# A change to a kernel

A Trainium2 kernel in raw Bass. Each change is traced through the code before it is run; then its result is given, and at the end why.

## The inputs

From the reference program:

~~~python
D_MODEL = 1024
BATCH = 1
SEQ = 256
DEPTH = 2
GRID_W = 64
CTX_LEN = 256
EPS = 1e-6
ROPE_BASE = 10000.0
QBLOCK = 128
N_MOD = 6
MLA_HEADS = 4
MLA_Q_RANK = 256
MLA_KV_RANK = 128
MLA_NOPE = 64
MLA_ROPE = 32
MLA_V = 64
MLA_SCALE = (MLA_NOPE + MLA_ROPE) ** -0.5
SWA_HEADS = 4
SWA_KV_HEADS = 2
SWA_HEAD_DIM = 64
SWA_WINDOW = 128
SWA_SCALE = SWA_HEAD_DIM ** -0.5
DIFF_HEADS = 4
DIFF_QK = 32
DIFF_V = 64
DIFF_SCALE = DIFF_QK ** -0.5
POOL_WINDOWS = (2, 4, 8, 16)
POOL_GROUP = 64
MIX_A = MLA_HEADS * MLA_V
MIX_B = SWA_HEADS * SWA_HEAD_DIM
MIX_C = DIFF_HEADS * DIFF_V
MIX_D = len(POOL_WINDOWS) * POOL_GROUP
D_MIX = MIX_A + MIX_B + MIX_C + MIX_D
IN_SIZES = (MLA_Q_RANK, MLA_KV_RANK, MLA_ROPE,
            SWA_HEADS * SWA_HEAD_DIM, SWA_KV_HEADS * SWA_HEAD_DIM, SWA_KV_HEADS * SWA_HEAD_DIM,
            2 * DIFF_HEADS * DIFF_QK, 2 * DIFF_HEADS * DIFF_QK, DIFF_HEADS * DIFF_V,
            MIX_D)
D_IN = sum(IN_SIZES)
N_EXPERT_GROUPS = 4
D_EXPERT = 512
def setup_inputs(seed: int = 0) -> dict:
    key = jax.random.key(seed)
    ks = jax.random.split(key, 24)
    f32 = jnp.float32
    def nrm(k, shape, scale):
        return jax.random.normal(k, shape, f32) * scale
    return {
        "x": nrm(ks[0], (BATCH, SEQ, D_MODEL), 1.0),
        "c": nrm(ks[1], (BATCH, D_MODEL), 1.0),
        "ctx": nrm(ks[2], (BATCH, CTX_LEN, D_MODEL), 1.0),
        "c_ctx": nrm(ks[3], (D_MODEL,), 1.0),
        "ada_w": nrm(ks[4], (DEPTH, D_MODEL, N_MOD * D_MODEL), 0.5 * D_MODEL ** -0.5),
        "ada_b": nrm(ks[5], (DEPTH, N_MOD * D_MODEL), 0.02),
        "norm_g": 1.0 + nrm(ks[6], (DEPTH, 4, D_MODEL), 0.05),
        "w_in": nrm(ks[7], (DEPTH, D_MODEL, D_IN), D_MODEL ** -0.5),
        "mla_q_gain": 1.0 + nrm(ks[8], (DEPTH, MLA_Q_RANK), 0.05),
        "mla_kv_gain": 1.0 + nrm(ks[9], (DEPTH, MLA_KV_RANK), 0.05),
        "mla_w_uq": nrm(ks[10], (DEPTH, MLA_Q_RANK, MLA_HEADS * (MLA_NOPE + MLA_ROPE)), MLA_Q_RANK ** -0.5),
        "mla_w_ukv": nrm(ks[11], (DEPTH, MLA_KV_RANK, MLA_HEADS * (MLA_NOPE + MLA_V)), MLA_KV_RANK ** -0.5),
        "swa_sink": nrm(ks[12], (DEPTH, SWA_HEADS), 0.5),
        "diff_lambda": nrm(ks[13], (DEPTH, 4, DIFF_QK), 0.1),
        "diff_subln": 1.0 + nrm(ks[14], (DEPTH, DIFF_V), 0.05),
        "pool_w": nrm(ks[15], (DEPTH, len(POOL_WINDOWS), POOL_GROUP, POOL_GROUP), POOL_GROUP ** -0.5),
        "pool_scale": 1.0 + nrm(ks[16], (DEPTH, MIX_D), 0.1),
        "w_out": nrm(ks[17], (DEPTH, D_MIX, D_MODEL), D_MIX ** -0.5),
        "router_gw": nrm(ks[18], (DEPTH, D_MODEL, N_EXPERT_GROUPS), D_MODEL ** -0.5),
        "router_gb": nrm(ks[19], (DEPTH, N_EXPERT_GROUPS), 0.01),
        "router_ew": nrm(ks[20], (DEPTH, D_MODEL, N_EXPERTS), D_MODEL ** -0.5),
        "router_eb": nrm(ks[21], (DEPTH, N_EXPERTS), 0.01),
        "exp_w_gu": nrm(ks[22], (DEPTH, N_EXPERTS, D_MODEL, 2 * D_EXPERT), D_MODEL ** -0.5),
        "exp_w_down": nrm(ks[23], (DEPTH, N_EXPERTS, D_EXPERT, D_MODEL), D_EXPERT ** -0.5),
    }
def setup_inputs(seed=0):
    import zlib
    import numpy as np
    out = dict(_drawn_inputs(seed))
    spreads = {}
    factors = {'mla_kv_gain': 8.0,
     'swa_sink': 64.0,
     'router_gb': 3.499,
     'diff_subln': 5.161,
     'router_eb': 5.585}
    for name, (base, spread) in spreads.items():
        noise = np.random.default_rng([zlib.crc32(name.encode()), seed]).standard_normal(out[name].shape)
        drawn = base * np.exp(spread * noise) if base else spread * noise
        out[name] = jnp.asarray(drawn.astype(out[name].dtype))
    for name, factor in factors.items():
        out[name] = (out[name] * factor).astype(out[name].dtype)
    return out
~~~

## The kernel

This version passes the check below. Parts that the changes do not touch are left out, as marked.

~~~python
import concourse.bass as bass
from concourse import mybir
from contextlib import ExitStack
import numpy as np
F32 = mybir.dt.float32
BF16 = mybir.dt.bfloat16
I32 = mybir.dt.int32
ALU = mybir.AluOpType
ACT = mybir.ActivationFunctionType
AX = mybir.AxisListType
ds = bass.ds
P = 128
D = 1024
KD = D // P
SEQ = 256
NTOK = 512
DEPTH = 2
# ... lines 18 to 25 left out
DIFF_QK = 32
DIFF_SCALE = DIFF_QK ** -0.5
N_EXP, N_GRP, PER_GRP, F_EXP = 16, 4, 4, 512
BLK = 32
MORE = NTOK // BLK - 1
QUADS = P // BLK
MAXBLK = (2 * NTOK + N_EXP * (BLK - 1)) // BLK
COLS = MAXBLK + 3
# ... lines 34 to 39 left out
CST = {}
def constants():
    cols, parts = 0, []
    def put(name, a):
        nonlocal cols
        full = np.zeros((P, a.shape[1]), np.float32)
        full[:a.shape[0]] = a
        CST[name] = (cols, cols + a.shape[1])
        cols += a.shape[1]
        parts.append(full)
# ... lines 50 to 58 left out
        row = np.repeat(np.arange(rows), GRID_W).astype(np.float32)
# ... lines 60 to 86 left out
    put("earlier", np.tile((np.arange(4)[None, :] < np.arange(4)[:, None]).reshape(1, 16), (P, 1)))
    for layer, tiles in ((0, 4), (1, 2)):
        put(f"within{layer}", np.tile(np.arange(16 * tiles) % tiles > 0, (P, 1)))
    put("count", np.tile(np.arange(64), (P, 1)))
    put("quad", np.arange(P)[:, None] // BLK)
    for layer, tiles in ((0, 4), (1, 2)):
        put(f"token{layer}", QUADS * np.tile(np.arange(P)[:, None] + P * np.arange(tiles)[None], (1, 2)))
    half = (np.arange(P) // DIFF_QK) % 2
# ... lines 95 to 100 stand in the diff
    def __init__(self, nc, ctx, known):
        self.nc, self.ctx, self.known = nc, ctx, known
        self.sems, self.count, self.where, self.bank_of = {}, {}, {}, {}
    def sem(self, name):
        if name not in self.sems:
            self.sems[name] = self.ctx.enter_context(self.nc.semaphore(name))
        return self.sems[name]
    def mark(self, family, *keys, by=1):
        self.count[family] = self.count.get(family, 0) + by
        for key in keys:
            assert key not in self.where, key
            self.where[key] = (family, self.count[family])
        return self.sem(family), by
    def name(self, family, key):
        self.where[key] = (family, self.count[family])
    def at(self, *key):
        if self.known is None:
            return self.sem("unknown"), 1
        family, n = self.known.where[key]
        return self.sem(family), n
    def bank(self, *job):
        return (self.known or self).bank_of.get(job, 0)
def hybrid_block(nc, A, out, known=None):
    ctx = ExitStack()
    with ctx:
        M = Marks(nc, ctx, known)
        mark, at, sem = M.mark, M.at, M.sem
        def sb(name, shape, dt=F32):
            return ctx.enter_context(nc.sbuf_tensor(name, shape, dt))
        def scratch(name, shape, dt=F32):
            return nc.dram_tensor(name, shape, dt, kind="Internal").ap()
        h_rows = [scratch(f"h_rows{L}", (NTOK if L == 0 else SEQ, D)) for L in range(DEPTH)]
# ... lines 133 to 138 stand in the diff
        x_tok = sb("x_tok", [P, 4, D])
        hT = sb("hT", [P, KD, NTOK])
        R1 = sb("R1", [P, 4 * D])
        rows = R1[:, :].rearrange("p (t d) -> p t d", t=4)
        mixT = hT
        spare_w = sb("spare_w", [P, 4 * D])
        def part(region, lo, n, s=None, **kw):
            a = region[:, lo:lo + n]
            return a.rearrange(s, **kw) if s else a
# ... lines 148 to 171 left out
        gate3_row = [part(W[0], s * D, D) for s in range(2)]
        ya = [part(R1 if i < 2 else spare_w, i % 2 * 2 * D, D) for i in range(4)]
        yb = [part(R1 if i < 2 else spare_w, (i % 2 * 2 + 1) * D, D) for i in range(4)]
        lat = sb("lat", [P, 4 * NTOK])
# ... lines 176 to 178 left out
        y_sb = [part(lat, i * 256, 256) for i in range(2)]
# ... lines 180 to 194 left out
        cst = sb("cst", [P, CST["loaded"][1]])
# ... lines 196 to 223 left out
        st = sb("st", [P, 8, 8])
# ... lines 225 to 233 left out
        rs = sb("rs", [P, 40, 4])
        r4 = sb("r4", [P, 2, 4, 4])
        vals = sb("vals", [P, 2, 64])
        spos = sb("spos", [P, 8], I32)
        spos_t = sb("spos_t", [P, 2, 8], I32)
        spos_f = sb("spos_f", [P, 2, 8])
# ... lines 240 to 247 stand in the diff
        T_NB, T_START, T_CUM, T_TOTAL = 0, 16, 32, 48
        psum = ctx.enter_context(nc.psum_tensor("psum", [P, 8, 512], F32))
        RING, B_SUM, B_ADA = range(6), 6, 7
        def C(name, rows_=P):
            a, b = CST[name]
            return cst[0:rows_, a:b]
        ident = C("ident")
        inv_count = C("inv_count").rearrange("p (j t) -> p j t", j=2)
# ... lines 256 to 261 left out
        def tiles(L):
            return q_tokens(L) // P
# ... lines 264 to 282 left out
        for L in range(DEPTH):
# ... lines 284 to 334 left out
        def _(pe):
            last_read = {}
# ... lines 337 to 342 left out
            def take(*job, banks=RING):
                bank = min(banks, key=lambda x: taken.get(x, -1))
                reuse(bank, ("read",) + job)
                M.bank_of[job] = bank
                return psum[:, bank, :]
# ... lines 348 to 374 left out
                def tile(name, w, t, lo, hi):
                    col, _ = TILES[name]
                    m, p0 = (MLA_ROPE, MLA_NOPE) if name == "kr" else (P, 0)
                    for k in range(KD):
                        if name in ("cq0", "ckv"):
                            for s in range(lo // SEQ, hi // SEQ):
                                pe.wait_ge(*at("h", L, s, k))
                        if name in ("bq0", "bq1"):
                            for b in range(2):
                                c0 = b * P + int(name[2]) * 64
                                mm = nc.tensor.matmul(t[64 * b:64 * b + 64, lo:hi], w[:, k, c0:c0 + 64], hT[:, k, lo:hi],
                                                      start=(k == 0), stop=(k == KD - 1), skip_group_check=True)
                        else:
                            mm = nc.tensor.matmul(t[p0:p0 + m, lo:hi], w[:, k, col:col + m], hT[:, k, lo:hi],
                                                  start=(k == 0), stop=(k == KD - 1))
                    return mm
# ... lines 391 to 397 left out
                            tile(name, w, take(name, L), 0, SEQ).then_inc(*mark(S, ("filled", name, L)))
# ... lines 399 to 543 left out
                        nc.tensor.transpose(t[0:64, 0:P], row_src[:, :], ident).then_inc(*mark(S, ("filled", "rowT", L)))
# ... lines 545 to 590 left out
            def out_diff(L, tt):
                pe.wait_ge(*at("mixT", L, tt))
                for half in range(2):
# ... lines 594 to 598 left out
                    mm.then_inc(*mark(f"pe_out{L}", ("filled", "ot", L, tt, half), *used))
            def turn_out(L, tt):
                for half in range(2):
                    pe.wait_ge(*at("x", L, 1, tt, half))
# ... lines 603 to 606 left out
                    mm.then_inc(*mark(f"pe_out{L}", ("filled", "xt", L, tt, half)))
            def logits(L, tt):
# ... lines 609 to 613 left out
                mm.then_inc(*mark(f"pe_out{L}", ("filled", "lg", L, tt)))
# ... lines 615 to 632 left out
            def route(L):
                S, nt = f"pe_route{L}", q_tokens(L) // P
                pe.wait_ge(*at("chosen", L))
                t = take("rk", L)
                n = 16 * nt
                nc.tensor.matmul(t[:, 0:n], C("before"), chosen[:, 0:n], start=True, stop=False)
                nc.tensor.matmul(t[:, 0:n], ones[:, :], prefix[:, 0:n], start=False, stop=True)
                nc.tensor.matmul(t[:, n:n + 16], ones[:, :], prefix[:, 0:n].rearrange("p (e t) -> p e t", t=nt)[:, :, nt - 1], start=True, stop=True)\
                    .then_inc(*mark(S, ("filled", "rk", L)))
                pe.wait_ge(*at("slot_hot", L))
# ... lines 643 to 657 stand in the diff
                    pe.wait_ge(x_ready, g + 1)
                    for k in range(KD):
                        w = w_gu[place][k // 4]
                        if landed is not None and k % 4 == 0:
                            pe.wait_ge(sem(f"w_{('lo', 'hi')[k // 4]}{place}"), landed)
                            pe.sem_inc(sem("pe_hold"), 1)
                        for j in range(QUADS):
                            mm = nc.tensor.matmul(gu_ps[BLK * j:BLK * j + BLK, 0:256], xgT[:, k, :], w[:, k % 4, j, :, :],
# ... lines 666 to 669 left out
                def down(g, place):
                    pe.wait_ge(y_copied, g + 1)
                    pe.sem_inc(sem("pe_hold"), 1)
                    pe.wait_ge(actT_ready, g + 1)
                    for b in range(4):
                        for j in range(QUADS):
                            mm = nc.tensor.matmul(y_ps[BLK * j:BLK * j + BLK, 0:256], actT[:, b, :], w_dn[place][:, b, j * 256:(j + 1) * 256],
                                                  start=(b == 0), stop=(b == 3), skip_group_check=True)
                    mm.then_inc(y_done, 1)
                pe.wait_ge(*at("tab", L))
                def expert(triple, place, first=False):
                    before = L * uses(place)
                    n_blocks = pe.value_load(tabs[L][0:1, ds(triple * 3 + (T_NB + place), 1)], min_val=1, max_val=MORE + 1)
                    start = pe.value_load(tabs[L][0:1, ds(triple * 3 + (T_START + place), 1)], min_val=0, max_val=MAXBLK)
                    landed = (triple + (before + 1)) * 16
# ... lines 685 to 696 stand in the diff
                    for place in range(3):
                        expert(triple, place)
                expert(N_EXP // 3, 0)
                total = pe.value_load(tabs[L][0:1, T_TOTAL:T_TOTAL + 1], min_val=N_EXP, max_val=MAXBLK)
# ... lines 701 to 706 stand in the diff
                for kk in range(KD // 2):
                    t = take("yT", L, s, kk)
                    for i in range(2):
                        k = 2 * kk + i
                        for tt in range(2):
                            mm = nc.tensor.transpose(t[:, (2 * i + tt) * P:(2 * i + tt + 1) * P],
                                                     yb[2 * s + tt][:, k * P:(k + 1) * P], ident)
                    mm.then_inc(*mark(S, ("filled", "yT", L, s, kk)))
            S0 = "pe_start"
            pe.wait_ge(*at("soon"))
            for tt in range(4):
                pe.wait_ge(*at("xs", 0, tt))
            for k in range(KD):
# ... lines 720 to 722 left out
                mm.then_inc(*mark(S0, ("filled", "x0", k)))
# ... lines 724 to 728 left out
            nc.tensor.transpose(t[:, P:P + 96], bias_rows[0:96, :], ident[0:96, 0:96])\
                .then_inc(*mark(S0 + "_vec", ("filled", "vec")))
# ... lines 731 to 734 left out
            for L in range(DEPTH):
                if L:
                    pe.wait_ge(*at("banks_out", L - 1))
                    turn_combined("pe_comb", L, 0)
                project(L)
                latent_projections(L)
                mix(L)
# ... lines 742 to 747 stand in the diff
        @block.scalar
        def _(act):
            a = nc.scalar.activation
            squared = {}
            def square(S, tag, k, src, n, buf):
# ... lines 753 to 755 left out
                a(sq[buf][:, 0:n], src, ACT.Square).then_inc(*mark(S, ("sq", tag, k)))
            def finish_rstd(S, tag, last, span, width, free, bank=B_SUM):
# ... lines 758 to 764 left out
                a(rstd[:, lo:hi], rstd[:, lo:hi], ACT.Exp, scale=-0.5).then_inc(*mark(S, ("rstd", tag)))
            def norm_stats(L, tt, junk):
                S = f"act_norm{L}{tt}"
                a(junk, x_tok[:, tt, :], ACT.Square, accum_out=rs[:, 26, tt:tt + 1]).then_inc(*mark(S, ("x_sq", L, tt)))
                act.wait_ge(*at("x_sq", L, tt))
                a(rs[:, 28, tt:tt + 1], rs[:, 26, tt:tt + 1], ACT.Ln, scale=1.0 / D, bias=C("eps")).then_inc(*mark(S, ("x_ln", L, tt)))
                act.wait_ge(*at("x_ln", L, tt))
                a(rs[:, 29, tt:tt + 1], rs[:, 28, tt:tt + 1], ACT.Exp, scale=-0.5).then_inc(*mark(S, ("x_rstd", L, tt)))
            def half_stats(S, key, col, tt, src, between=None):
                c = [rs[:, col + i, tt:tt + 1] for i in range(5)]
                a(rstd[:, :], src(0), ACT.Square, accum_out=c[0]).then_inc(*mark(S, (key, "sq", 0)))
# ... lines 776 to 778 left out
                a(c[1], c[0], ACT.Identity, scale=1.0 / D, bias=C("eps")).then_inc(*mark(S, (key, "part")))
                a(rstd[:, :], src(1), ACT.Square, accum_out=c[2]).then_inc(*mark(S, (key, "sq", 1)))
                act.wait_ge(*at(key, "sq", 1))
                a(c[3], c[2], ACT.Ln, scale=1.0 / D, bias=c[1]).then_inc(*mark(S, (key, "ln")))
                act.wait_ge(*at(key, "ln"))
                a(c[4], c[3], ACT.Exp, scale=-0.5).then_inc(*mark(S, (key, "rstd")))
            def modulate_combined(L, s):
                S = f"act_mod{L}{s}"
                act.wait_ge(*at("amp", L, 0))
                for kk in range(KD // 2):
                    src = read(act, "yT", L, s, kk)
                    for i in range(2):
                        k = 2 * kk + i
                        a(hT[:, k, s * SEQ:(s + 1) * SEQ], src[:, i * SEQ:(i + 1) * SEQ], ACT.Identity,
                          scale=amp[L][:, 0, k, s:s + 1], bias=mod[L][:, k, s:s + 1])\
                            .then_inc(*mark(S, ("h", L, s, k), *([("read", "yT", L, s, kk)] if i else [])))
            def copy(S, dst, job, n=NTOK, lo=0, hi=P, scale=1.0, keys=()):
                src = read(act, *job)[lo:hi, 0:n]
                a(dst, src, ACT.Copy, scale=scale).then_inc(*mark(S, ("read", *job), *keys))
# ... lines 798 to 839 left out
            def mix(L):
# ... lines 841 to 843 left out
                def softmax(u):
# ... lines 845 to 852 left out
                    for v in range(2 if kind == "diff" else 1):
                        if v == 1 and U[u - 1][0] == "diff":
                            act.wait_ge(*at("prob", L, u - 1))
                        a((prob[u % (AHEAD + 1)] if v == 0 else prob2)[:, 0:nk], read(act, "s", L, u, v)[:, 0:nk], ACT.Exp,
                          bias=s_[:, v:v + 1], accum_out=s_[:, 2 + v:3 + v])\
# ... lines 858 to 861 left out
                def probs_out(u):
# ... lines 863 to 865 left out
                    if u >= 2:
                        act.wait_ge(*at("filled", "o", L, u - 2))
# ... lines 868 to 891 left out
            def diff_rstd(L, q):
                S = f"act_mix{L}"
                act.wait_ge(*at("dsum", L, q))
                a(dstat[:, q, 4:8], dstat[:, q, 0:4], ACT.Ln, scale=1.0 / 64, bias=C("eps")).then_inc(*mark(S, ("dln", L, q)))
                act.wait_ge(*at("dln", L, q))
                a(dstat[:, q, 8:12], dstat[:, q, 4:8], ACT.Exp, scale=-0.5).then_inc(*mark(S, ("drstd", L, q)))
            def merge_diff(L, q):
                src = read(act, "mT", L, "diff", q)[:, 0:2 * P].rearrange("p (j c) -> p j c", j=2)
                a(mixT[:, 4:6, q * P:(q + 1) * P], src, ACT.Copy).then_inc(*mark(f"act_mix{L}", ("read", "mT", L, "diff", q), ("mixT", L, q)))
            def project_out(L):
# ... lines 902 to 904 left out
                def x_half(tt):
                    def src(half):
                        act.wait_ge(*at("x", L, 1, tt, half))
                        return x_tok[:, tt, half * 512:half * 512 + 512]
                    return src
                def evict(tt):
                    src = read(act, "xt", L, tt, 0).rearrange("p (k t) -> p k t", k=4)
                    a(hT[:, 0:4, tt * P:(tt + 1) * P], src, ACT.Copy).then_inc(*mark(S, ("read", "xt", L, tt, 0), ("xT", L, tt, 0)))
# ... lines 913 to 924 left out
                    else:
                        half_stats(S, ("x2", L, tt), 32, tt, x_half(tt), lambda: evict(n - 1))
            def route(L):
                S, nt = f"act_route{L}", tiles(L)
                act.wait_ge(*at("g_shift", L))
# ... lines 930 to 935 stand in the diff
                def silu(g):
                    act.wait_ge(gu_done, g + 1)
# ... lines 938 to 943 stand in the diff
                    for j in range(QUADS):
                        act.dma_start(y_rows[ds(n * BLK - BLK, BLK), j * 256:(j + 1) * 256], y_sb[par][BLK * j:BLK * j + BLK, :])\
# ... lines 946 to 953 stand in the diff
                silu(1)
                y_out(1, 0)
                with act.Fori(1, (total + 1) >> 1) as pair:
                    for par in range(2):
                        g = pair * 2 + par
                        silu(g)
                        y_out(g, 1 - par)
                with act.If((total & 1) < 1):
                    y_out(total, 1)
                act.sem_inc(sem("hold_act"), 1)
            def combine(L):
                S, nt = f"act_comb{L}", tiles(L)
                def y_stats(tt):
                    act.wait_ge(*at("y_sum", L, tt))
                    a(yb[tt], ya[tt], ACT.Square, accum_out=rs[:, 20, tt:tt + 1]).then_inc(*mark(S, ("y_sq", L, tt)))
                    act.wait_ge(*at("y_sq", L, tt))
# ... lines 970 to 975 stand in the diff
                    if L == 0:
                        for tt in (2 * s, 2 * s + 1):
                            act.wait_ge(*at("x", L, 2, tt))
                            norm_stats(1, tt, ya[tt])
                        modulate_combined(1, s)
            act.preload_act_table_set(LN_EXP)
            with nc.allow_non_contiguous_dma(reason="small vectors"):
                act.dma_start(c_sb[:, 0, :], A["c"].rearrange("o (p k) -> p (o k)", p=P)).then_inc(*mark("dma_c", by=16))
                act.dma_start(c_sb[:, 1, :], A["c_ctx"].rearrange("(p k) -> p k", p=P)).then_inc(*mark("dma_c", ("c",), by=16))
                lo, hi = CST["soon"]
                act.dma_start(cst[:, lo:hi], A["constants"][:, lo:hi]).then_inc(*mark("dma_soon", ("soon",), by=16))
                for i, (lo, src) in enumerate([
# ... lines 988 to 991 left out
                    act.dma_start(vec_rows[lo:lo + src.shape[0], :], src).then_inc(*mark("dma_vec", by=16))
                act.dma_start(bias_rows[0:96, :], A["ada_b"].rearrange("l (m p) -> (l m) p", p=P))\
                    .then_inc(*mark("dma_vec", ("vec_rows",), by=16))
            def rest_of_loads():
                with nc.allow_non_contiguous_dma(reason="small vectors"):
                    _, lo = CST["soon"]
                    act.wait_ge(*at("staged", item_no[("in", 0, 0)]))
                    act.dma_start(cst[:, lo:], A["constants"][:, lo:CST["loaded"][1]]).then_inc(*mark("dma_const", ("const",), by=16))
                    small_weights(act, 0, "dma_small0")
                    for L in range(DEPTH):
                        for dst, src in ((rt_b[:, L, 0:4], A["router_gb"][L]), (rt_b[:, L, 4:20], A["router_eb"][L]),
# ... lines 1003 to 1005 left out
                            act.dma_start(dst, src.partition_broadcast(P)).then_inc(*mark("dma_rows", by=16))
                        M.name("dma_rows", ("rows", L))
            act.wait_ge(*at("c"))
            a(c_t[:, :, :], c_sb[:, :, :], ACT.Exp, scale=-1.0).then_inc(*mark("act_start", ("c_exp",)))
# ... lines 1010 to 1020 left out
            for L in range(DEPTH):
# ... lines 1022 to 1025 left out
                if L == 0:
                    act.wait_ge(*at("lam_dots"))
                    a(dlp[:, :, :, 0:1].rearrange("p a b c -> p (a b c)"), dls[:, :], ACT.Exp).then_inc(*mark("act_lam", ("lam_exp",)))
# ... lines 1029 to 1036 left out
        def _(v):
            tt_, ts, stt = nc.vector.tensor_tensor, nc.vector.tensor_scalar, nc.vector.scalar_tensor_tensor
# ... lines 1039 to 1186 left out
            def add_out(L):
# ... lines 1188 to 1202 left out
                    nc.vector.tensor_copy(hT[:, 4:8, tt * P:(tt + 1) * P], src).then_inc(*mark(S, ("read", "xt", L, tt, 1), ("xT", L, tt, 1)))
                def scale(tt):
# ... lines 1205 to 1225 left out
            def route(L):
                S, nt = f"v_route{L}", q_tokens(L) // P
                n = [0]
                def step(ins, *keys):
                    n[0] += 1
                    ins.then_inc(*mark(S, ("step", L, n[0]), *keys))
                    v.wait_ge(*at("step", L, n[0]))
                ne, m = 16 * nt, 5 * nt
                v.wait_ge(*at("read", "lg", L, nt - 1))
# ... lines 1235 to 1237 left out
                tt_(tied4, other, own, ALU.is_equal).then_inc(*mark(S, ("tied", L)))
                tt_(over4, other, own, ALU.is_gt).then_inc(*mark(S, ("over", L)))
                v.wait_ge(*at("tied", L))
                tied16 = tied[:, 0:16 * m].rearrange("p (m c) -> p m c", c=16)
                tt_(tied16, tied16, C("earlier").unsqueeze(1).to_broadcast([P, m, 16]), ALU.mult).then_inc(*mark(S, ("tied_earlier", L)))
# ... lines 1243 to 1251 left out
                for which in range(2):
                    ts(at_most[:, 0:ne], rank[:, 4 * nt:20 * nt], float(which), None, ALU.is_equal).then_inc(*mark(S, ("ranked", L, which)))
# ... lines 1254 to 1265 left out
                step(nc.vector.tensor_copy(spos[:, 0:2 * nt].rearrange("p (w t) -> p w t", w=2), rs[:, 11:13, 0:nt]), ("spos", L))
                n2 = 2 * nt
                ts(spos_t[:, 0, 0:n2], spos[:, 0:n2], BLK - 1, None, ALU.bitwise_and)
                step(ts(spos_t[:, 1, 0:n2], spos[:, 0:n2], 5, None, ALU.logical_shift_right))
                step(nc.vector.tensor_copy(spos_f[:, :, 0:n2], spos_t[:, :, 0:n2]))
                tt_(place_hot[:, 0:n2, :], spos_f[:, 0, 0:n2].unsqueeze(2).to_broadcast([P, n2, BLK]),
                    C("count")[:, 0:BLK].unsqueeze(1).to_broadcast([P, n2, BLK]), ALU.is_equal).then_inc(*mark(S, ("place_hot", L)))
# ... lines 1273 to 1285 stand in the diff
                step(red(s1(0), g_, AX.X, ALU.max))
                step(tt_(r4[:, 0, 0:nt, :], g_, s1(0).unsqueeze(2).to_broadcast([P, nt, 4]), ALU.subtract), ("g_shift", L))
                e_ = lg[:, 4 * nt:20 * nt].rearrange("p (g t j) -> p t g j", g=4, t=nt)
                for which in range(2):
                    step(tt_(vals[:, which, 0:ne].rearrange("p (t g j) -> p t g j", g=4, t=nt), e_,
                             picked[:, which, 0:ne].rearrange("p (t g j) -> p t g j", g=4, t=nt), ALU.mult))
                step(red(rs[:, 1:3, 0:nt], vals[:, :, 0:ne].rearrange("p w (t e) -> p w t e", t=nt), AX.X, ALU.add))
                step(tt_(s1(6), s1(2), s1(1), ALU.subtract), ("top_diff", L))
                v.wait_ge(*at("g_exp", L))
                step(red(s1(3), r4[:, 1, 0:nt, :], AX.X, ALU.add))
                step(nc.vector.reciprocal(s1(4), s1(3)))
                v.wait_ge(*at("top_exp", L))
                step(ts(s1(5), s1(7), 1.0, None, ALU.add))
# ... lines 1299 to 1304 stand in the diff
                def x_turn(par):
                    nc.vector.transpose(xgT[:, :, :].rearrange("p k s -> p (k s)"), xg[par]).then_inc(x_ready, 1)
                def block(g, par):
                    v.wait_ge(sem(f"gathered{1 - par}{L}"), ((g + 1) >> 1) * 16 + 16)
                    v.sem_inc(sem("v_hold"), 1)
                    v.wait_ge(gu_done, g + 1)
                    x_turn(1 - par)
                    v.wait_ge(silu_ready, g + 1)
                    tt_(act_rows.rearrange("p (b r) -> p r b", b=4), silu_g.rearrange("p (r b) -> p r b", b=4),
                        psum[:, 1, P:2 * P].rearrange("p (r b) -> p r b", b=4), ALU.mult).then_inc(act_ready, 1)
                    if not isinstance(g, int) or g:
                        v.wait_ge(y_done, g)
                        v.sem_inc(sem("v_hold"), 1)
# ... lines 1318 to 1320 left out
                total = v.value_load(tabs[L][0:1, T_TOTAL:T_TOTAL + 1], min_val=N_EXP, max_val=MAXBLK)
                v.sem_inc(act_ready, 1)
# ... lines 1323 to 1329 left out
                v.wait_ge(x_ready, ((total + 1) >> 1) * 2 + 1)
                nc.vector.memset(rs[:, 31, 0:1], 0.0).then_inc(*mark(f"v_comb{L}", ("banks_out", L)))
            def combine(L):
                S, nt = f"v_comb{L}", tiles(L)
                def add(tt):
                    v.wait_ge(*at("ya", L, tt))
                    ts(ya[tt], ya[tt], rs[:, 9, tt:tt + 1], None, ALU.mult).then_inc(*mark(S, ("y1", L, tt)))
                    v.wait_ge(*at("y1", L, tt))
                    v.wait_ge(*at("yb", L, tt))
                    stt(ya[tt], yb[tt], rs[:, 10, tt:tt + 1], ya[tt], ALU.mult, ALU.add).then_inc(*mark(S, ("y_sum", L, tt)))
                def add_to_x(tt):
                    v.wait_ge(*at("gate3_row", L, tt // 2))
                    v.wait_ge(*at("y_rstd", L, tt))
                    stt(ya[tt], ya[tt], rs[:, 22, tt:tt + 1], gate3_row[tt // 2], ALU.mult, ALU.mult).then_inc(*mark(S, ("y_norm", L, tt)))
# ... lines 1344 to 1349 stand in the diff
                        add(tt)
                    for tt in pair:
                        add_to_x(tt)
                    if L == 0:
                        for tt in pair:
                            scale_rows(S, 1, tt, yb[tt])
            def scale_rows(S, L, tt, dst):
                v.wait_ge(*at("x_rstd", L, tt))
                ts(dst, x_tok[:, tt, :], rs[:, 29, tt:tt + 1], None, ALU.mult).then_inc(*mark(S, ("xs", L, tt)))
            def shared_rows():
                S = "v_rows"
                v.wait_ge(*at("rows", DEPTH - 1))
# ... lines 1362 to 1369 left out
                red(dls[:, :], dlp[:, :, :, :].rearrange("p l a c -> p (l a) c"), AX.X, ALU.add).then_inc(*mark(S, ("lam_dots",)))
# ... lines 1371 to 1377 left out
            ts(c_t[:, :, :], c_t[:, :, :], 1.0, None, ALU.add).then_inc(*mark(S0, ("c1",)))
# ... lines 1379 to 1382 left out
            tt_(silu_c[:, :, 0:2].rearrange("p k s -> p s k"), c_sb[:, :, :], c_t[:, :, :], ALU.mult).then_inc(*mark(S0, ("silu_c",)))
# ... lines 1384 to 1392 left out
            nc.vector.tensor_copy(ada_bT[:, :], t[:, P:P + 96]).then_inc(*mark(S0, ("read", "vec")))
# ... lines 1394 to 1413 left out
        def _(g_):
            gt = nc.gpsimd.tensor_tensor
            def cosines(L):
                S = f"g_rope{L}"
                order = ["kr", "bk", "bq0", "bq1", "qa0", "qa1", "qa2", "qa3", "dq0", "dk0", "dq1", "dk1"]
                for n, name in enumerate(order):
# ... lines 1420 to 1425 left out
                    gt(rope_c[n % 2][lo:hi, :], x, C("cos_" + kind)[lo:hi, :], ALU.mult).then_inc(*mark(S, ("x_cos", L, name)))
            def pooling(L, j):
                S, ns = f"g_pool{L}", q_tokens(L) // SEQ
                n = [0]
                def step(ins, *keys):
                    n[0] += 1
                    ins.then_inc(*mark(S, ("pstep", L, j, n[0]), *keys))
                    g_.wait_ge(*at("pstep", L, j, n[0]))
# ... lines 1434 to 1450 left out
            def vectors(L):
                S = f"g_vec{L}"
                g_.wait_ge(*at("amp", L, 2))
                if L:
                    g_.wait_ge(*at("filled", "rowT", L - 1))
# ... lines 1456 to 1460 left out
                if L:
                    g_.wait_ge(*at("filled", "lg", L - 1, tiles(L - 1) - 1))
# ... lines 1463 to 1467 left out
                g_.dma_start(vec_out[L], row_sb[0:64, :]).then_inc(*mark(f"dma_vec_out{L}", ("vec_out", L), by=16))
                g_.wait_ge(*at("vec_out", L))
            def vector_row(L, which, s, dst, key):
                src = vec_out[L].rearrange("(j k) p -> j (k p)", k=KD)[2 * which + s]
                g_.dma_start(dst, src.partition_broadcast(P)).then_inc(*mark(f"dma_{key}{L}{s}", (key, L, s), by=16))
            def route(L):
                S, nt = f"g_route{L}", tiles(L)
                g_.wait_ge(*at("roped", L, "dk1"))
                vector_row(L, ROW_GATE1, 0, gate1_row, "gate1_row")
                g_.wait_ge(*at("sq_used", ("ckv", L), 0))
# ... lines 1478 to 1483 stand in the diff
                        vector_row(L, ROW_GATE1, 1, gate1_row, "gate1_row")
                        vector_row(L, ROW_AMP2, 1, amp2_row, "amp2_row")
                    if tt:
                        g_.wait_ge(*at("h_stored", L, tt - 1))
                    g_.wait_ge(*at("shift2_row", L, tt // 2))
                    dst = h_out.rearrange("p (a k r) -> p a k r", a=QUADS, k=KD)
                    gt(dst, h_scaled[tt % 2].rearrange("p (a r k) -> p a k r", k=KD, a=QUADS),
                       shift2_row.rearrange("p (a r k) -> p a k r", k=KD, a=QUADS), ALU.add).then_inc(*mark(S, ("h_tile", L, tt)))
                    g_.wait_ge(*at("h_tile", L, tt))
                    g_.dma_start(h_rows[L][tt * P:(tt + 1) * P, :], h_out).then_inc(*mark(f"dma_h{L}{tt}", ("h_stored", L, tt), by=16))
                    if tt == 1 and nt > 2:
                        vector_row(L, ROW_SHIFT2, 1, shift2_row, "shift2_row")
            def experts(L):
                x_ready, col_ready = sem(f"x_ready{L}"), sem(f"col_ready{L}")
                h_parts = h_rows[L].rearrange("t (a c) -> (t a) c", a=QUADS)
                g_.wait_ge(*at("slots", L))
                for tt in range(tiles(L)):
                    g_.wait_ge(*at("h_stored", L, tt))
                def gather(g, par):
                    nc.gpsimd.tensor_copy(slot_col[:, par:par + 1], slots[:, ds(g, 1)]).then_inc(col_ready, 1)
                    g_.wait_ge(col_ready, g + 1)
# ... lines 1505 to 1512 stand in the diff
                with g_.Fori(0, pairs) as pair:
                    for par in range(2):
# ... lines 1515 to 1522 stand in the diff
                    vector_row(L, ROW_GATE3, s, gate3_row[s], "gate3_row")
                for par in range(2):
                    g_.wait_ge(sem(f"y_stored{par}{L}"), ((total + (1 - par)) >> 1) * (16 * QUADS) + 16 * QUADS)
                g_.sem_inc(sem("hold"), 1)
                g_.wait_ge(*at("banks_out", L))
                for tt in range(q_tokens(L) // P):
                    for which, dst in ((0, ya[tt]), (1, yb[tt])):
                        g_.indirect_dma_start(dst, None, y_rows,
                                              bass.IndirectOffsetOnAxis(ap=spos[:, which * (q_tokens(L) // P) + tt:which * (q_tokens(L) // P) + tt + 1], axis=0))\
                            .then_inc(*mark(f"dma_y{L}{tt}{which}", ("yb" if which else "ya", L, tt), by=16))
            g_.wait_ge(*at("staged", item_no[("in", 0, 3)]))
            lo, hi = CST["zeros"]
            for half in range(2):
                g_.dma_start(y_rows.rearrange("(p n) (h d) -> p n h d", p=P, h=2)[:, :, half, :],
                             A["constants"][:, lo:hi].unsqueeze(1).to_broadcast([P, y_rows.shape[0] // P, D // 2]))\
                    .then_inc(*mark("dma_y_zero", ("y_zero", half), by=16))
# ... lines 1539 to 1547 left out
        def _(sp):
            def load(n):
# ... lines 1550 to 1555 left out
                sp.dma_start(dst, stage_source(it)).then_inc(*mark(f"dma_stage{buf}", ("staged", n), by=16))
# ... lines 1557 to 1565 left out
            sp.dma_start(x_tok[:, 0:2, :], A["x"][0].rearrange("(t p) d -> p t d", p=P)).then_inc(*mark("dma_x0", ("x_rows", 0), by=16))
            sp.dma_start(x_tok[:, 2:4, :], A["ctx"][0].rearrange("(t p) d -> p t d", p=P)).then_inc(*mark("dma_x1", ("x_rows", 1), by=16))
            load(0)
            for L in range(DEPTH):
                lo, hi = (1, n_stage0) if L == 0 else (n_stage0, len(items))
                if L:
                    cum = sp.value_load(tabs[L - 1][0:1, T_CUM + N_EXP - 3:T_CUM + N_EXP - 2], min_val=1, max_val=MAXBLK)
                    for n, done in enumerate(DONE.values()):
                        sp.wait_ge(sem(f"{done}{L - 1}"), cum)
                        sp.sem_inc(sem("sp_hold"), 1)
# ... lines 1576 to 1581 left out
                sp.wait_ge(*at("filled", "o", L, len(units(L)) - 1))
                sp.wait_ge(*at("filled", "pool", L, 1))
# ... lines 1584 to 1589 left out
                sp.wait_ge(*at("filled", "lg", L, tiles(L) - 1))
# ... lines 1591 to 1629 left out
~~~

## The check

Each version is built for the chip and then run in the instruction-level simulator with its race detector on. The run must end, and the outputs must be finite and agree with the reference within bounds. A version can fail by a data race, a semaphore race, a deadlock, NaN or inf, wrong values, a read of memory that it has not written, or a refusal by the build. The simulator fills memory that was never written with NaN and refuses most reads of bytes that still belong to an earlier tile. The race detector takes semaphore waits and drains, with what follows from them, as order. Queue order serves between TensorE's matmuls and transposes, except in the row-tile case below; on another engine it does not order a compute instruction's write after an earlier compute instruction's read, whatever the distance. It also counts as data races, when nothing orders them, two engines on one PSUM bank and 32-partition quadrant, reads included; two matmuls from different row tiles of one tiling mode into one bank and quadrant; and two Pool instructions in which different Q7 cores both read or both write the same 16 partitions, the cores being counted from each operand's start partition. A wait on an engine's compute instruction covers its earlier compute instructions. Most reads of SBUF or PSUM bytes last written under another tensor's name are refused, padding included.

## Change 1, to the kernel above

~~~diff
--- before.py
+++ after.py
@@ -95,6 +95,7 @@
     put("parity", np.stack([1 - half, half], 1))
     CST["loaded"] = (0, cols)
     put("zeros", np.zeros((P, D // 2)))
+    put("tokens", np.tile(QUADS * np.arange(SEQ), (P, 1)))
     return np.concatenate(parts, 1)
 CONSTANTS = constants()
 class Marks:
@@ -133,6 +134,7 @@
         y_rows = scratch("y_rows", (BLK * (MAXBLK + 1), D))
         vec_out = [scratch(f"vec_out{L}", (8 * KD, P)) for L in range(DEPTH)]
         ROW_GATE1, ROW_AMP2, ROW_GATE3, ROW_SHIFT2 = range(4)
+        LAST = DEPTH - 1
         EXP_W = 12 * D
         W = [sb(f"weights{i}", [P, EXP_W]) for i in range(2)]
         stage = [W[i // 3][:, i % 3 * 4 * D:(i % 3 + 1) * 4 * D] for i in range(6)]
@@ -240,8 +242,14 @@
         chosen = sb("chosen", [P, 64])
         over, tied = (part(lat, i * 320, 320) for i in range(2))
         at_most, pos_of = part(lat, 640, 64), part(lat, 704, 2 * 64, "p (w c) -> p w c", w=2)
-        place_hot = part(lat, 0, 8 * BLK, "p (i s) -> p i s", i=8)
+        place_hot, slot_hot = (part(lat, i * 8 * BLK, 8 * BLK, "p (i s) -> p i s", i=8) for i in range(2))
         block_id = part(lat, 3 * NTOK, 8 * COLS, "p (i b) -> p i b", i=8)
+        block_w = part(lat, 3 * NTOK + 4 * COLS + 4, 4 * COLS, "p (i b) -> p i b", i=4)
+        tokens, hot = (part(x_tok[:, 2, :], i * SEQ, SEQ) for i in range(2))
+        slot_pair = part(x_tok[:, 2, :], 2 * SEQ, 2 * COLS, "p (v b) -> p v b", v=2)
+        pair_col = part(x_tok[:, 2, :], 2 * SEQ + 2 * COLS, 2)
+        gate3_last = x_tok[:, 3, :]
+        ACC = range(4, 8)
         slots = sb("slots", [P, COLS], I32)
         slot_col = sb("slot_col", [P, 2], I32)
         tabs = [sb(f"tab{L}", [P, 64], I32) for L in range(DEPTH)]
@@ -643,15 +651,42 @@
                 t = take("st", L)
                 for i in range(2 * nt):
                     for a in range(QUADS):
-                        mm = nc.tensor.matmul(t[BLK * a:BLK * a + BLK, 0:COLS], place_hot[:, i, :], block_id[:, i, :],
+                        mm = nc.tensor.matmul(t[BLK * a:BLK * a + BLK, 0:COLS], slot_hot[:, i, :], block_id[:, i, :],
                                               start=(i == 0), stop=(i == 2 * nt - 1), skip_group_check=True)
                 mm.then_inc(*mark(S, ("filled", "st", L)))
+                if L == LAST:
+                    pe.wait_ge(*at("block_w", L))
+                    t = take("sw", L)
+                    for i in range(2 * nt):
+                        for a in range(QUADS):
+                            mm = nc.tensor.matmul(t[BLK * a:BLK * a + BLK, 0:COLS], place_hot[:, i, :], block_w[:, i, :],
+                                                  start=(i == 0), stop=(i == 2 * nt - 1), skip_group_check=True)
+                    mm.then_inc(*mark(S, ("filled", "sw", L)))
             def experts(L):
                 for bank in (1, 3):
                     pe.wait_ge(*at(*last_read[bank]))
                 gu_ps, y_ps = psum[:, 1, :], psum[:, 3, :]
                 x_ready, act_ready, actT_ready = sem(f"x_ready{L}"), sem(f"act_ready{L}"), sem(f"actT_ready{L}")
                 gu_done, y_done, y_copied = sem(f"gu_done{L}"), sem(f"y_done{L}"), sem(f"y_copied{L}")
+                scattered, hot_ready = sem("scattered"), sem("hot_ready")
+                if L == LAST:
+                    pe.wait_ge(*at("hot_zero"))
+                    for bank in ACC:
+                        pe.wait_ge(*at(*last_read[bank]))
+                        mm = nc.tensor.matmul(psum[:, bank, :], hot[:, 0:P], cst[:, 0:512], start=True, stop=True, skip_group_check=True)
+                    mm.then_inc(scattered, 1)
+                def scatter(g):
+                    if L < LAST:
+                        return
+                    pe.wait_ge(hot_ready, g + 1)
+                    pe.sem_inc(sem("pe_hold"), 1)
+                    pe.wait_ge(y_copied, g + 2)
+                    for tt in range(tiles(L)):
+                        for a in range(QUADS):
+                            q = slice(BLK * a, BLK * a + BLK)
+                            mm = nc.tensor.matmul(psum[:, ACC[a], tt * 256:(tt + 1) * 256], hot[q, tt * P:(tt + 1) * P], y_sb[0][q, :],
+                                                  start=False, stop=True, skip_group_check=True, tile_position=(BLK * a, 0))
+                    mm.then_inc(scattered, 1)
                 def gate_up(g, place, landed=None):
                     pe.wait_ge(act_ready, g + 1)
                     pe.sem_inc(sem("pe_hold"), 1)
@@ -685,12 +720,14 @@
                     gate_up(start, place, landed)
                     if not first:
                         down(start - 1, (place + 2) % 3)
+                        scatter(start - 1)
                     pe.wait_ge(sem(f"w_dn{place}"), landed)
                     pe.sem_inc(sem("pe_hold"), 1)
                     with pe.If(n_blocks > 1):
                         with pe.Fori(start + 1, start + n_blocks) as g:
                             gate_up(g, place)
                             down(g - 1, place)
+                            scatter(g - 1)
                 for place in range(3):
                     expert(0, place, first=(place == 0))
                 with pe.Fori(1, N_EXP // 3) as triple:
@@ -701,6 +738,10 @@
                 down(total - 1, 0)
                 pe.wait_ge(y_done, total)
                 pe.sem_inc(gu_done, 1)
+                if L == LAST:
+                    scatter(total - 1)
+                    pe.wait_ge(scattered, total + 1)
+                    pe.sem_inc(*mark("pe_acc", ("acc",)))
             def turn_combined(S, L, s):
                 for tt in (2 * s, 2 * s + 1):
                     pe.wait_ge(*at("xs", L, tt))
@@ -742,6 +783,10 @@
                 project_out(L)
                 route(L)
                 experts(L)
+        def by_token(tt, half):
+            return psum[:, ACC[2 * half]:ACC[2 * half] + 2, tt * 256:(tt + 1) * 256]
+        def halves(x):
+            return x.rearrange("p (h b c) -> p h b c", h=2, b=2)
         def read(eng, *job):
             eng.wait_ge(*at("filled", *job))
             return psum[:, M.bank(*job), :]
@@ -930,6 +975,8 @@
                 a(r4[:, 1, 0:nt, :], r4[:, 0, 0:nt, :], ACT.Exp).then_inc(*mark(S, ("g_exp", L)))
                 act.wait_ge(*at("top_diff", L))
                 a(rs[:, 7, 0:nt], rs[:, 6, 0:nt], ACT.Exp).then_inc(*mark(S, ("top_exp", L)))
+                if L == LAST:
+                    copy(S, slot_pair[:, 1, :], ("sw", L), COLS)
             def experts(L):
                 gu_done, silu_ready = sem(f"gu_done{L}"), sem(f"silu_ready{L}")
                 y_done, y_copied = sem(f"y_done{L}"), sem(f"y_copied{L}")
@@ -938,6 +985,9 @@
                     a(silu_g, psum[:, 1, 0:P], ACT.Silu).then_inc(silu_ready, 1)
                 def y_out(n, par):
                     act.wait_ge(y_done, n)
+                    if L == LAST:
+                        a(y_sb[0], psum[:, 3, 0:256], ACT.Copy).then_inc(y_copied, 1)
+                        return
                     act.wait_ge(sem(f"y_stored{par}{L}"), ((n + 1) >> 1) * (16 * QUADS))
                     a(y_sb[par], psum[:, 3, 0:256], ACT.Copy).then_inc(y_copied, 1)
                     act.wait_ge(y_copied, n + 1)
@@ -946,8 +996,9 @@
                             .then_inc(sem(f"y_stored{par}{L}"), 16)
                 act.wait_ge(*at("tab", L))
                 act.wait_ge(*at("y_zero", 1))
-                for par in range(2):
-                    act.sem_inc(sem(f"y_stored{par}{L}"), 16 * QUADS)
+                if L < LAST:
+                    for par in range(2):
+                        act.sem_inc(sem(f"y_stored{par}{L}"), 16 * QUADS)
                 act.sem_inc(y_copied, 1)
                 total = act.value_load(tabs[L][0:1, T_TOTAL:T_TOTAL + 1], min_val=N_EXP, max_val=MAXBLK)
                 silu(0)
@@ -970,6 +1021,23 @@
                     a(rs[:, 21, tt:tt + 1], rs[:, 20, tt:tt + 1], ACT.Ln, scale=1.0 / D, bias=C("eps")).then_inc(*mark(S, ("y_ln", L, tt)))
                     act.wait_ge(*at("y_ln", L, tt))
                     a(rs[:, 22, tt:tt + 1], rs[:, 21, tt:tt + 1], ACT.Exp, scale=-0.5).then_inc(*mark(S, ("y_rstd", L, tt)))
+                if L == LAST:
+                    act.wait_ge(*at("acc"))
+                    for half in range(2):
+                        if half:
+                            act.wait_ge(*at("y_gated", 1, nt - 1))
+                        for tt in range(nt):
+                            a(halves(yb[tt])[:, half], by_token(tt, half), ACT.Square, accum_out=rs[:, 20 + 2 * half, tt:tt + 1])\
+                                .then_inc(*mark(S, ("acc_sq", half, tt)))
+                    act.wait_ge(*at("acc_sq", 0, nt - 1))
+                    a(rs[:, 21, 0:nt], rs[:, 20, 0:nt], ACT.Identity, scale=1.0 / D, bias=C("eps")).then_inc(*mark(S, ("y_part",)))
+                    act.wait_ge(*at("y_part"))
+                    for tt in range(nt):
+                        act.wait_ge(*at("acc_sq", 1, tt))
+                        a(rs[:, 23, tt:tt + 1], rs[:, 22, tt:tt + 1], ACT.Ln, scale=1.0 / D, bias=rs[:, 21, tt:tt + 1]).then_inc(*mark(S, ("y_ln", L, tt)))
+                        act.wait_ge(*at("y_ln", L, tt))
+                        a(rs[:, 24, tt:tt + 1], rs[:, 23, tt:tt + 1], ACT.Exp, scale=-0.5).then_inc(*mark(S, ("y_rstd", L, tt)))
+                    return
                 for s in range(nt // 2):
                     for tt in (2 * s, 2 * s + 1):
                         y_stats(tt)
@@ -1273,13 +1341,17 @@
                 tt_(block_id[:, 0:n2, :], spos_f[:, 1, 0:n2].unsqueeze(2).to_broadcast([P, n2, COLS]),
                     C("count")[:, 0:COLS].unsqueeze(1).to_broadcast([P, n2, COLS]), ALU.is_equal).then_inc(*mark(S, ("block_id", L)))
                 v.wait_ge(*at("place_hot", L))
-                tt_(place_hot[:, 0:n2, :], place_hot[:, 0:n2, :], C(f"token{L}").unsqueeze(2).to_broadcast([P, n2, BLK]), ALU.mult)\
+                tt_(slot_hot[:, 0:n2, :], place_hot[:, 0:n2, :], C(f"token{L}").unsqueeze(2).to_broadcast([P, n2, BLK]), ALU.mult)\
                     .then_inc(*mark(S, ("slot_hot", L)))
                 for off, src in ((T_NB, nb32[:, 1:17]), (T_START, start32[:, 0:16]), (T_CUM, start32[:, 1:17]), (T_TOTAL, start32[:, 16:17])):
                     ins = ts(tabs[L][:, off:off + src.shape[1]], src, 1.0 / BLK, None, ALU.mult)
                 step(ins, ("tab", L))
                 t = read(v, "st", L)
-                ts(slots[:, :], t[:, 0:COLS], C("quad"), None, ALU.add).then_inc(*mark(S, ("read", "st", L), ("slots", L)))
+                if L == LAST:
+                    ts(slots[:, :], t[:, 0:COLS], C("quad"), None, ALU.add).then_inc(*mark(S, ("slots", L)))
+                    nc.vector.tensor_copy(slot_pair[:, 0, :], t[:, 0:COLS]).then_inc(*mark(S, ("read", "st", L)))
+                else:
+                    ts(slots[:, :], t[:, 0:COLS], C("quad"), None, ALU.add).then_inc(*mark(S, ("read", "st", L), ("slots", L)))
                 def s1(i):
                     return rs[:, i, 0:nt]
                 g_ = lg[:, 0:4 * nt].rearrange("p (t g) -> p t g", t=nt)
@@ -1299,6 +1371,10 @@
                 step(nc.vector.reciprocal(s1(8), s1(5)))
                 step(tt_(s1(9), s1(8), s1(4), ALU.mult))
                 step(tt_(s1(10), s1(9), s1(7), ALU.mult), ("weights", L))
+                if L == LAST:
+                    w = rs[:, 9:11, 0:nt].unsqueeze(3).to_broadcast([P, 2, nt, COLS])
+                    step(tt_(block_w[:, 0:n2, :].rearrange("p (w t) b -> p w t b", w=2), block_id[:, 0:n2, :].rearrange("p (w t) b -> p w t b", w=2), w, ALU.mult),
+                         ("block_w", L))
             def experts(L):
                 x_ready, gu_done, silu_ready = sem(f"x_ready{L}"), sem(f"gu_done{L}"), sem(f"silu_ready{L}")
                 act_ready, actT_ready, y_done = sem(f"act_ready{L}"), sem(f"actT_ready{L}"), sem(f"y_done{L}")
@@ -1344,6 +1420,19 @@
                     v.wait_ge(*at("y_norm", L, tt))
                     dst = x_tok[:, tt, :] if L == 0 else ya[tt]
                     tt_(dst, ya[tt], x_tok[:, tt, :], ALU.add).then_inc(*mark(S, ("x", L, 2, tt)))
+                if L == LAST:
+                    v.wait_ge(*at("acc"))
+                    v.wait_ge(*at("gate3_row", L, 0))
+                    for half in reversed(range(2)):
+                        if half == 0:
+                            v.wait_ge(*at("acc_sq", 0, nt - 1))
+                        for tt in range(nt):
+                            tt_(halves(ya[tt])[:, half], by_token(tt, half), halves(gate3_last)[:, half], ALU.mult).then_inc(*mark(S, ("y_gated", half, tt)))
+                    for tt in range(nt):
+                        v.wait_ge(*at("y_gated", 0, tt))
+                        v.wait_ge(*at("y_rstd", L, tt))
+                        stt(ya[tt], ya[tt], rs[:, 24, tt:tt + 1], x_tok[:, tt, :], ALU.mult, ALU.add).then_inc(*mark(S, ("x", L, 2, tt)))
+                    return
                 for s in range(nt // 2):
                     pair = (2 * s, 2 * s + 1)
                     for tt in pair:
@@ -1478,6 +1567,13 @@
                 vector_row(L, ROW_SHIFT2, 0, shift2_row, "shift2_row")
                 g_.wait_ge(*at("filled", "o", L, len(units(L)) - 1))
                 vector_row(L, ROW_AMP2, 0, amp2_row, "amp2_row")
+                if L == LAST:
+                    for tt in (2, 3):
+                        g_.wait_ge(*at("xs", L, tt))
+                    lo, hi = CST["tokens"]
+                    g_.dma_start(tokens, A["constants"][:, lo:hi]).then_inc(*mark("dma_tokens", ("tokens",), by=16))
+                    vector_row(L, ROW_GATE3, 0, gate3_last, "gate3_row")
+                    nc.gpsimd.memset(hot, 0.0).then_inc(*mark("g_hot", ("hot_zero",)))
                 for tt in range(nt):
                     g_.wait_ge(*at("h_scaled", L, tt))
                     if tt == 1 and nt > 2:
@@ -1505,8 +1601,19 @@
                     g_.sem_inc(sem("hold"), 1)
                     g_.indirect_dma_start(xg[par], None, h_parts, bass.IndirectOffsetOnAxis(ap=slot_col[:, par:par + 1], axis=0))\
                         .then_inc(sem(f"gathered{par}{L}"), 16)
+                def spread(g):
+                    nc.gpsimd.tensor_copy(pair_col, slot_pair[:, :, ds(g, 1)].squeeze(2)).then_inc(sem("pair_ready"), 1)
+                    g_.wait_ge(sem("pair_ready"), g + 1)
+                    g_.sem_inc(sem("hold"), 1)
+                    g_.wait_ge(sem("scattered"), g + 1)
+                    g_.sem_inc(sem("hold"), 1)
+                    nc.gpsimd.tensor_scalar(hot, tokens, pair_col[:, 0:1], pair_col[:, 1:2], ALU.is_equal, ALU.mult).then_inc(sem("hot_ready"), 1)
                 gather(0, 0)
                 gather(1, 1)
+                if L == LAST:
+                    g_.wait_ge(*at("read", "sw", L))
+                    g_.wait_ge(*at("read", "st", L))
+                    g_.wait_ge(*at("tokens"))
                 g_.wait_ge(*at("tab", L))
                 total = g_.value_load(tabs[L][0:1, T_TOTAL:T_TOTAL + 1], min_val=N_EXP, max_val=MAXBLK)
                 pairs = (total + 1) >> 1
@@ -1515,8 +1622,12 @@
                         g_.wait_ge(x_ready, pair * 2 + (par + 1))
                         g_.sem_inc(sem("hold"), 1)
                         gather(pair * 2 + (par + 2), par)
+                        if L == LAST:
+                            spread(pair * 2 + par)
                 for par in range(2):
                     g_.wait_ge(sem(f"gathered{par}{L}"), pairs * 16 + 16)
+                if L == LAST:
+                    return
                 g_.wait_ge(sem(f"lo_done{L}"), total)
                 g_.sem_inc(sem("hold"), 1)
                 for s in range(tiles(L) // 2):
~~~

### Trace

1. Hunks, in order.
- New constant `tokens`, placed after `loaded`.
- `LAST = 1`.
- `slot_hot` split from `place_hot`; `block_w` in `lat`; `tokens`, `hot`, `slot_pair`, `pair_col` in `x_tok[:, 2]`; `gate3_last` in `x_tok[:, 3]`; `ACC` = banks 4..7.
- PE route: `st` reads `slot_hot`; new job `sw`.
- PE experts: four zeroing matmuls into banks 4..7; `scatter` with row tiles; `scattered`, `hot_ready`.
- `scatter` calls after each `down`; a final `scatter` and the `acc` mark.
- Helpers `by_token`, `halves`.
- ACT: copy of `sw`; `y_out` in the last layer copies into `y_sb[0]` only, with no DMA; `y_stored` seeds dropped; new combine from PSUM.
- DVE: `slot_hot`, `slot_pair[:, 0]` copy, `block_w`, new combine.
- Pool: `tokens` DMA, `gate3_last`, `hot` memset, `spread`, early return.

2. Layout. MAXBLK = (1024 + 16·31)//32 = 47, so COLS = 50. In `lat` (2048 columns): `place_hot` 0..256, `slot_hot` 256..512, `y_sb` 0..256 and 256..512, `block_id` 1536..1936. In layer 1, n2 = 4, so `block_id` uses 1536..1736. `block_w` starts at 1536+200+4 = 1740 and ends at 1940, clear of it. In `x_tok[:, 2]`: tokens 0..256, hot 256..512, slot_pair 512..612, pair_col 612..614. All ranges are disjoint and no SBUF is added.

3. `slot_hot` overlaps `tied` (320..640) and `over`. It is written after `v.wait_ge(*at("place_hot", L))`, a wait on a later DVE instruction than the ranking ones, which covers them.

4. Reuse of `x_tok[:, 2:4]`. Pool waits `at("xs", 1, tt)` for tt = 2, 3. `scale_rows` reads `x_tok` after waiting `x_rstd`, which follows ACT's Square of `x_tok`. Both old readers are ordered before the new DMAs and the memset. `slot_pair[:, 0]` is written by DVE after `filled st`, which follows its own step waits, later than `xs`.

5. `sw` and `place_hot` against `y_sb[0]`. PE reads `place_hot` (lat 0..256) in `sw`; ACT's first copy into `y_sb[0]` waits `y_done >= 1`, incremented by a later matmul, which covers it. DVE's write of `place_hot` precedes `block_w`, which PE waited on.

6. Zeroing matmuls. `hot[:, 0:P]` is zero after `hot_zero`; `cst[:, 0:512]` is loaded constants; output is 512 fp32, one bank each. With `start=True` over 128 partitions all bits of each bank end set, so later `start=False` matmuls add onto 0, as the Trainium skill's page "PSUM — Partial Sum Buffer" describes the bits. Each bank first waits for `last_read[bank]`, including `st` and `sw` readers if they sit there. `scattered` becomes 1.

7. Row tiles. `scatter` sends row tile a (partitions 32a..32a+32) to bank `ACC[a]`, for both tt. No bank receives two row tiles of the 32-row mode. The neighbouring `gate_up` and `down` write banks 1 and 3. Both operands start at partition 32a, matching `tile_position=(BLK * a, 0)`.

8. `hot` handshake. spread(0) waits `scattered >= 1`, writes `hot`, `hot_ready` = 1. scatter(0) waits `hot_ready >= 1`, then `scattered` = 2. spread(1) waits `scattered >= 2`. The pattern holds to the end: `scattered` finishes at total+1. With odd total, spread(total) waits total+1, which is reached. `pair_col` is rewritten by spread(g+1)'s copy directly after spread(g)'s `tensor_scalar` reads it, with `gather`'s copy and its `col_ready` wait in between: Pool order is gather(g+3) with `g_.wait_ge(col_ready, ...)`, then spread(g+1). A wait on that later Pool instruction covers the earlier `tensor_scalar`, so this pair is ordered.

9. Deadlock? Pool trip g: wait `x_ready >= g+1`, gather(g+2), spread(g), needing scatter(g-1). PE order: gate_up(g+1), down(g), scatter(g). gate_up(g+1) needs gather(g+1), issued in trip g-1 before spread(g-1). scatter(g) needs spread(g), in trip g, needing `x_ready >= g+1` and scatter(g-1), both earlier. `y_copied >= g+2` comes from y_out(g+1), which needs `y_done >= g+1` from down(g) and follows silu(g+1) or silu(g+2)? ACT order is silu(0), silu(1), y_out(1), silu(2), y_out(2): y_out(g+1) follows silu(g+1), needing gate_up(g+1), already issued. At the end `pe.sem_inc(gu_done, 1)` comes before `scatter(total - 1)`, so silu(total) is released for odd total. No cycle appears in the printed lines.

10. `y_sb[0]`, write after read. It is now the single buffer. Writer: `act.wait_ge(y_done, n)` then `a(y_sb[0], psum[:, 3, 0:256], ACT.Copy)`. Reader: scatter(g) reads `y_sb[0][q, :]` holding block g, written by y_out(g+1). The next write is y_out(g+2), waiting `y_done >= g+2`, incremented by down(g+1). PE order: down(0), scatter(0), gate_up(2), down(1). The `y_done` increment to 2 sits on a matmul issued after scatter(0). The check states that a wait on an engine's compute instruction covers its earlier compute instructions, and the page "TensorE: Matmul & The Clock Gate" states that matmuls start and end in program order, row-tiled ones included. The overwrite is therefore ordered after the read. Last block: y_out(total) follows down(total-1), which follows scatter(total-2).

11. Values. `slot_pair[:, 0, b]` holds 4·token for slot r on partition 32a+r; `tokens` holds 4·j. `is_equal` times the weight gives the one-hot. An empty slot has id 0 and matches token 0, but its weight from `sw` is 0, and its y comes from a gathered real row. `block_w` order (w t) matches `spos` and `rs[:, 9:11]`. Bank a holds columns a·256.. of D; `by_token(tt, half)` takes banks 4+2·half and the next, shape [P, 2, 256], matching `halves`. The sum of squares is split over rs 20 and 22, combined through bias rs 21. The result is (y·gate)·rstd + x, as before. Column index up to total ≤ 47 < 50.

12. Combine bank conflicts. ACT reads banks 4,5 while DVE reads 6,7. ACT half 1 waits `y_gated 1`, DVE half 0 waits `acc_sq 0`. No shared bank at once. Both wait `acc`, issued after `scattered >= total + 1`.

13. Removed waits. The Pool's early return drops `lo_done`, `y_stored`, `banks_out` waits. They guarded `gate3_row` in `W[0]` and the gathers into `ya`/`yb`. Now `ya`, `yb` for tt = 0, 1 lie in `R1` and are written after `acc`, which covers all PE work and, through `y_copied`, ACT's. DVE's own trailing x_turn is covered by `v.wait_ge(x_ready, ...)`. Where `xg`, `silu_g` and `act_rows` live is left out. If `xg` is in `R1`, trailing gather(2·pairs+1) into `xg[1]` is issued after `x_ready`, and nothing printed makes ACT or DVE wait for it. This stays open on unseen lines.

14. Operand legality. The Pool `tensor_scalar` has SBUF-only operands, two fp32 pointer scalars, all from partition 0. `is_equal` with `mult` on Pool: the Trainium skill does not say. The Pool copy with `ds(g, 1)` reads a [P, 2] strided view within the row. Each DVE instruction has one PSUM input.

15. Weighing. No printed line yields a certain fault. The riskiest new access is the single `y_sb[0]` overwrite, closed by `act.wait_ge(y_done, n)` on a matmul issued after the scatter. Open points are the unguarded trailing gather against `ya`/`yb` and the Pool operator pair. The forecast is a pass, with a data race as the next candidate.

Verdict before the run: it passes the check (chance of passing: 57 in 100).

### Result

The version passed the check. It also gave the right result on a Trainium2 chip.

## Why change 1 passed

A near version failed with a data race:

~~~text
PsumBankConflict: PSUM bank conflict (core 0): PE WRITE(psum) and the earlier PE WRITE(psum) both use PSUM bank 6, partitions 0-31, and nothing orders them: the earlier instruction is PE instruction #3663 and engine PE is only synchronized with PE instructions through #3660. PSUM collision: two Tensor Engine matmuls from different row tiles (stationary operands at SBUF partitions 32 and 0, tiling mode 32x128) write the same PSUM bank quadrant (partitions 0-127 and 0-127) without ordering. The PE array runs different row tiles of one tiling mode concurrently; on trn2 this is NRT error 1004 (PSUM_COLLISION) at 4 or more fp32 columns per matmul and silently wrong sums at 1-2 columns.
[cut]
~~~

From that version to this one (the hunks that bear on the fault; 4 others are left out):

~~~diff
--- before.py
+++ after.py
@@ -682,8 +682,9 @@
                     pe.sem_inc(sem("pe_hold"), 1)
                     pe.wait_ge(y_copied, g + 2)
-                    for tt, a in ((0, 0), (0, 2), (1, 1), (1, 3), (1, 0), (1, 2), (0, 1), (0, 3)):
-                        q = slice(BLK * a, BLK * a + BLK)
-                        mm = nc.tensor.matmul(psum[:, ACC[2 * tt + a // 2], a % 2 * 256:(a % 2 + 1) * 256], hot[q, tt * P:(tt + 1) * P], y_sb[0][q, :],
-                                              start=False, stop=True, skip_group_check=True, tile_position=(BLK * a, 0))
+                    for tt in range(tiles(L)):
+                        for a in range(QUADS):
+                            q = slice(BLK * a, BLK * a + BLK)
+                            mm = nc.tensor.matmul(psum[:, ACC[a], tt * 256:(tt + 1) * 256], hot[q, tt * P:(tt + 1) * P], y_sb[0][q, :],
+                                                  start=False, stop=True, skip_group_check=True, tile_position=(BLK * a, 0))
                     mm.then_inc(scattered, 1)
                 def gate_up(g, place, landed=None):
~~~

The riskiest place is `scatter`, whose matmuls run in four row tiles, their operands starting at partition `BLK * a`, and each write all 128 partitions of a bank. The rule is in the message and on the Trainium skill's page "PSUM — Partial Sum Buffer": two TensorE writes from different row tiles of one tiling mode into one bank and quadrant collide, and queue order does not separate them.

The line that keeps it right is the destination `psum[:, ACC[a], tt * 256:(tt + 1) * 256]`. The bank depends on `a` alone, so banks 4, 5, 6 and 7 each receive one row tile, for both `tt`.

The near version wrote to `ACC[2 * tt + a // 2]`, so row tiles 0 and 1 share a bank, as do 2 and 3. In its order, `(1, 1)` has its stationary operand at partition 32 and goes to `ACC[2]`, bank 6. Two matmuls later `(1, 0)`, at partition 0, goes to bank 6 again, with no wait between. That matches the message: bank 6, partitions 32 and 0, tiling mode 32x128; the earlier write, #3663, is `(1, 1)`, the first matmul of that `scatter` into bank 6. Disjoint columns do not help, since the conflict is per bank and quadrant. At 256 fp32 columns the message gives error 1004 on trn2; no run of the near version on a chip is shown.

The trace in hindsight. Step 7 decided it: one row tile per bank. Step 10 closed the single `y_sb[0]` buffer through `y_done`.

Step 2 is false at "All ranges are disjoint": `place_hot` and `y_sb[0]` share columns 0..256 of `lat`, and `slot_hot` and `y_sb[1]` share 256..512; step 5 orders the first pair, the last layer no longer writes `y_sb[1]`, and in layer 0 `y_out`'s wait for `y_done`, on a matmul after those of `st`, orders the second pair. Step 14 should read at most one PSUM input: the `block_w` multiply and the final `stt` have none. Step 11's bound "up to total ≤ 47" holds for `spread`, which reads `slot_pair`. The unchanged `gather(pair * 2 + (par + 2), par)`, which reads `slots`, reaches column 2·pairs+1, which is 49 for total = 47, still below `COLS` = 50.

Step 13 rested on left-out lines, the place of `xg`; step 6 on `reuse`, not printed, for `last_read`; step 4's order for `slot_pair[:, 0]` on the DVE call order, not printed. The result settles two doubts: the build accepts `is_equal` with `mult` on Pool, and the detector found no race of the trailing gather with `ya` or `yb`.

To carry over. When a change adds matmuls whose operands start at different partitions (row tiles), list the PSUM bank of each one in issue order and check that no bank and quadrant receives two row tiles of one tiling mode without a wait or an explicit drain between them; disjoint columns are no separation.
